# A change to a kernel

A Trainium2 kernel in Tile for eight cores. Each change is traced through the code before it is run; then its result is given, and at the end why.

## The inputs

From the reference program:

~~~python
D_MODEL = 2048
BATCH = 1
SEQ = 256
DEPTH = 1
BW = D_MODEL // 4
N_BRANCH = 3
HG_HEADS = 4
HG_DIM = BW // HG_HEADS
HG_CHUNK = 16
S5_GROUP = 16
S5_GROUPS = BW // S5_GROUP
S5_STATE = 64
DT_MIN = 0.001
DT_MAX = 0.1
SB_HEADS = 4
SB_DIM = BW // SB_HEADS
SB_BLOCK = 128
D_FF = 256 * ((8 * D_MODEL // 3 + 255) // 256)
CONV_W = 3
EPS = 1e-6
IN_COLS = 8 * BW + N_BRANCH * D_MODEL
kernel_name = "hybrid_hgrn2_s5_stickbreak_block"
_drawn_inputs = setup_float32
def setup_float32(seed: int = 0) -> dict:
    key = jax.random.key(0)
    ks = jax.random.split(key, 24)
    f32 = jnp.float32
    nrm = lambda k, shape, s: jax.random.normal(k, shape, f32) * s
    gain = lambda k, shape: 1.0 + 0.02 * jax.random.normal(k, shape, f32)
    return {
        "x": nrm(ks[0], (BATCH, SEQ, D_MODEL), 1.0),
        "w_in": nrm(ks[1], (DEPTH, D_MODEL, IN_COLS), D_MODEL ** -0.5),
        "norm_mix_g": gain(ks[2], (DEPTH, D_MODEL)),
        "hg_lb_logits": nrm(ks[3], (DEPTH, BW), 0.1),
        "hg_norm_g": gain(ks[4], (DEPTH, BW)),
        "s5_a_re": -0.5 + nrm(ks[5], (DEPTH, S5_GROUPS, S5_STATE), 0.01),
        "s5_a_im": math.pi * jnp.arange(S5_STATE, dtype=f32) + nrm(ks[6], (DEPTH, S5_GROUPS, S5_STATE), 0.01),
        "s5_b_re": nrm(ks[7], (DEPTH, S5_GROUPS, S5_STATE, S5_GROUP), (2 * S5_GROUP) ** -0.5),
        "s5_b_im": nrm(ks[8], (DEPTH, S5_GROUPS, S5_STATE, S5_GROUP), (2 * S5_GROUP) ** -0.5),
        "s5_c_re": nrm(ks[9], (DEPTH, S5_GROUPS, S5_GROUP, S5_STATE), (2 * S5_STATE) ** -0.5),
        "s5_c_im": nrm(ks[10], (DEPTH, S5_GROUPS, S5_GROUP, S5_STATE), (2 * S5_STATE) ** -0.5),
        "s5_d": nrm(ks[11], (DEPTH, BW), 1.0),
        "s5_log_dt": jax.random.uniform(ks[12], (DEPTH, S5_GROUPS), f32, math.log(DT_MIN), math.log(DT_MAX)),
        "s5_w_glu": nrm(ks[13], (DEPTH, BW, 2 * BW), BW ** -0.5),
        "sb_q_g": gain(ks[14], (DEPTH, SB_DIM)),
        "sb_k_g": gain(ks[15], (DEPTH, SB_DIM)),
        "w_branch": nrm(ks[16], (DEPTH, N_BRANCH, BW, D_MODEL), BW ** -0.5),
        "w_out": nrm(ks[17], (DEPTH, D_MODEL, D_MODEL), D_MODEL ** -0.5),
        "norm_ffn_g": gain(ks[18], (DEPTH, D_MODEL)),
        "w_up": nrm(ks[19], (DEPTH, D_MODEL, 2 * D_FF), D_MODEL ** -0.5),
        "conv_w": nrm(ks[20], (DEPTH, CONV_W, 2 * D_FF), CONV_W ** -0.5),
        "w_down": nrm(ks[21], (DEPTH, D_FF, D_MODEL), D_FF ** -0.5),
    }
def setup_float32(seed=0):
    import zlib
    import numpy as np
    out = dict(_drawn_inputs(seed))
    spreads = {}
    factors = {'norm_mix_g': 3.145,
     'hg_norm_g': 8.0,
     's5_a_re': 64.0,
     's5_a_im': 45.656,
     's5_b_re': 64.0,
     's5_b_im': 63.28,
     's5_c_re': 63.4,
     's5_c_im': 64.0,
     's5_log_dt': 46.64,
     'sb_q_g': 24.622,
     'sb_k_g': 26.676,
     'norm_ffn_g': 11.202}
    for name, (base, spread) in spreads.items():
        noise = np.random.default_rng([zlib.crc32(name.encode()), seed]).standard_normal(out[name].shape)
        drawn = base * np.exp(spread * noise) if base else spread * noise
        out[name] = __import__('jax').numpy.asarray(drawn.astype(out[name].dtype))
    for name, factor in factors.items():
        out[name] = (out[name] * factor).astype(out[name].dtype)
    return out
def setup_inputs():
    return {k: jnp.asarray(v).astype(jnp.bfloat16) for k, v in setup_float32(0).items()}
~~~

## The kernel

This version passes the check below. Parts that the changes do not touch are left out, as marked.

~~~python
import math
import ml_dtypes
import numpy as np
import concourse.bass as bass
import concourse.tile as tile
from concourse import mybir
F32 = mybir.dt.float32
BF = mybir.dt.bfloat16
AF = mybir.ActivationFunctionType
OP = mybir.AluOpType
ALL8 = ("core_a", "core_b", "hbm")
HEADS = ("core_a", "core_b")
# ... lines 13 to 30 left out
def _tables():
    b = ml_dtypes.bfloat16
    ident = np.eye(128, dtype=np.float32)
# ... lines 34 to 36 left out
    for h in LEVELS:
        same = (s // (2 * h)) == (t // (2 * h))
        masks.append(same & ((s % (2 * h)) < h) & ((t % (2 * h)) >= h))
        late = ((t % (2 * h)) >= h) & ((s % (2 * h)) >= h) & (s <= t)
# ... lines 41 to 49 left out
    gm = np.zeros((128, 2, 4), np.float32)
# ... lines 51 to 57 left out
    bfc = np.concatenate([masks, spans, strict, tri], axis=1).astype(b)
# ... lines 59 to 61 left out
def kernel(tc, ins, outs):
# ... lines 63 to 65 left out
    PE, ACT, DVE, POOL, SP = nc.tensor, nc.scalar, nc.vector, nc.gpsimd, nc.sync
    bfa_np, bfc_np, f32c_np, jt_np = _tables()
    bfa_d = nc.inline_tensor(bfa_np, name="bfa")
    bfc_d = nc.inline_tensor(bfc_np, name="bfc")
    f32c_d = nc.inline_tensor(f32c_np, name="f32c")
    jt_d = nc.inline_tensor(jt_np, name="jt")
    after = mybir.DependencyInfo(mybir.DependencyClass.Sync, mybir.DependencyReason.DATA)
    later = mybir.DependencyInfo(mybir.DependencyClass.NoSync, mybir.DependencyReason.DATA)
    def order(first, second):
        tc.add_manual_dep(second.ins, first.ins.name, later, reason="issue order")
    table_now, table_users = [None], []
    def table(name):
        p = ACT.preload_act_table_set(name)
        for u in table_users + table_now:
            if u is not None:
                order(u, p)
        table_users.clear()
        table_now[0] = p
    def act(*a, **k):
        i = ACT.activation(*a, **k)
        order(table_now[0], i)
        table_users.append(i)
        return i
    LOGEXP, TRIG, SILU = "natural_log_exp_and_others", "trig_and_small", "silu_and_others"
    pid = nc.partition_id()
# ... lines 91 to 93 left out
    with ExitStack() as es:
        W = es.enter_context(tc.sbuf_pool(name="w", bufs=1))
        S = es.enter_context(tc.sbuf_pool(name="s", bufs=1))
        PS = es.enter_context(tc.psum_pool(name="ps", bufs=6))
        PG = es.enter_context(tc.psum_pool(name="pg", bufs=2))
        def ps(dt=F32, n=512):
            return PS.tile([128, n], dt, name="ps", tag="ps")
        def pg(dt=F32, n=512):
            return PG.tile([128, n], dt, name="pg", tag="pg")
        def sm(name, n=2):
            return S.tile([128, n], F32, name=name)
        def allgather(dst, src, pat, stream):
            with tc.collective(replica_groups=G, shared_outs=[dst], sems=1, stream=stream) as cc:
                (recv,) = cc.sems
                inc = cc.remote_dma_broadcast_einops(dst, src, remote_sem=recv, repeat=pat)
                cc.wait_inc(recv, inc, acquire=[dst])
# ... lines 110 to 114 left out
        chain, hold = [], [None]
        def wdma(dst, src, depth=3):
            i = SP.dma_start(out=dst, in_=src)
            if hold[0] is not None:
                tc.add_manual_dep(i.ins, hold[0].ins.name, after, reason="after the exchange")
                hold[0] = None
            if len(chain) >= depth:
                tc.add_manual_dep(i.ins, chain[-depth].ins.name, after, reason="bounded prefetch")
            chain.append(i)
            return i
# ... lines 125 to 128 left out
        def keep_warm(n):
            pw = pg()
            for _ in range(n):
                PE.matmul(pw[:], lhsT=wrm[:, 0:128], rhs=wrm[:], start=True, stop=True)
# ... lines 133 to 136 left out
        prow2 = W.tile([40, 128], BF, name="prow2")
# ... lines 138 to 140 left out
        ident_t = W.tile([128, 128], BF, name="ident")
        ident = ident_t[:]
# ... lines 143 to 157 left out
        def load_pj(k, n, depth):
            wdma(
                w_pj[:, k : k + n],
                w_in[0, 128 * k : 128 * k + 128 * n, bass.ds(pid * 512, 512)].rearrange("(k p) c -> p k c", p=128),
# ... lines 162 to 168 left out
            load_pj(k, 2, 5)
        w_su = W.tile([128, 16, 64], BF, name="w_su")
# ... lines 171 to 181 stand in the diff
        for ri, nm in ((0, "s5_c_re"), (1, "s5_c_im")):
            POOL.dma_start(out=c_sb[:, ri], in_=ins[nm][0].rearrange("g c n -> (g c) n"))
        POOL.dma_start(out=prow[0:1, 0:64], in_=ins["s5_d"][:, :])
        prm(1, ins["sb_q_g"][:, :])
        prm(2, ins["sb_k_g"][:, :])
        prm(3, ins["hg_norm_g"][:, :])
        identf = W.tile([128, 128], F32, name="identf")
        identf_t, identf = identf, identf[:]
        POOL.tensor_copy(identf, ident)
        jt = W.tile([128, 1], F32, name="jt")
        POOL.dma_start(out=jt[:], in_=jt_d[bass.ds(j, 1)].rearrange("a p c -> (a p) c"))
        w_ga = [W.tile([128, 16, 256], BF, name=f"w_ga{b}", tag=f"w_ga{b}") for b in range(3)]
        def load_gate(b, lo=0, hi=4):
            for q2 in range(lo, hi):
                wdma(
                    w_ga[b][:, 4 * q2 : 4 * q2 + 4],
                    w_in[0, 512 * q2 : 512 * q2 + 512, bass.ds(4096 + b * 2048 + pid * 256, 256)].rearrange("(k p) c -> p k c", p=128),
                )
# ... lines 200 to 205 stand in the diff
        mixg = mixg_t[:]
        prm_s, prm_t, epsb, cs1 = sm("prm_s", 4), sm("prm_t", 4), sm("epsb", 1), sm("cs1", 4)
        lr, li = prm_s[:, 0:2], prm_s[:, 2:4]
        dskip, qgain, kgain, hgain = (prm_t[:, i : i + 1] for i in range(4))
        dtt, mag, th, tau, rnd, ss2, rstd, gq = (sm(n) for n in ("dtt", "mag", "th", "tau", "rnd", "ss2", "rstd", "gq"))
        nr, ni, den, rden, zr, zi, tmp, t2, t3 = (sm(n) for n in ("nr", "ni", "den", "rden", "zr", "zi", "tmp", "t2", "t3"))
        ss = sm("ss", 4)
        MAGIC = 12582912.0
        DVE.memset(epsb[:], EPS)
        gate_state = dict(n=0, tiles={})
        def gates(n):
            for _ in range(n):
                m = gate_state["n"]
                if m >= 96:
                    return
                b, ct, k = m // 32, (m // 16) % 2, m % 16
                if m % 32 == 0:
                    gate_state["tiles"][b] = pg()
                PE.matmul(
                    gate_state["tiles"][b][:, 256 * ct : 256 * ct + 256],
                    lhsT=w_ga[b][:, k, 128 * ct : 128 * ct + 128],
                    rhs=hT[:, k],
                    start=(k == 0),
                    stop=(k == 15),
                )
                gate_state["n"] = m + 1
        def gate_out(b, gtt):
            DVE.tensor_tensor(
                gtt[:, b],
                gate_state["tiles"][b][:].rearrange("p (c t) -> p c t", c=2),
                rsb[:].unsqueeze(1).to_broadcast([128, 2, 256]),
                OP.mult,
            )
        def sigmoid_a(dst, src):
            DVE.tensor_scalar(dst, src, -1.0, 40.0, OP.mult, OP.min)
            act(dst, dst, AF.Exp)
        def sigmoid_b(dst):
            act(dst, dst, AF.Ln, bias=1.0)
            act(dst, dst, AF.Exp, scale=-1.0)
        if True:
# ... lines 246 to 273 left out
            def proj(q4):
                for h in range(4):
                    for k in range(4 * q4, 4 * q4 + 4):
                        PE.matmul(
# ... lines 278 to 282 left out
                            skip_group_check=True,
# ... lines 284 to 330 left out
            table(TRIG)
            DVE.tensor_scalar(rr, turns, MAGIC, MAGIC, OP.add, OP.subtract)
            DVE.tensor_tensor(turns, turns, rr, OP.subtract)
            cs = S.tile([128, 2, 2, 256], BF, name="cs", tag="cs")
            DVE.tensor_copy(cs1[:].rearrange("p (a b) -> p a b", a=2), turns[:, :, :, 1])
            act(cs1[:], cs1[:], AF.Sin, scale=2 * math.pi)
            act(cs[:], turns, AF.Sin, scale=2 * math.pi)
            table(LOGEXP)
            proj(1)
            proj(2)
# ... lines 341 to 346 stand in the diff
            DVE.tensor_scalar(nr[:], nr[:], -1.0, None, OP.add)
            DVE.tensor_tensor(t2[:], ni[:], li, OP.mult)
# ... lines 349 to 351 left out
            DVE.tensor_tensor(zr[:], zr[:], t2[:], OP.add)
            DVE.tensor_tensor(zi[:], zi[:], t3[:], OP.subtract)
            DVE.tensor_tensor(zr[:], zr[:], rden[:], OP.mult)
            DVE.tensor_tensor(zi[:], zi[:], rden[:], OP.mult)
            bb = S.tile([128, 2, 2, 16], F32, name="bb")
            btm = S.tile([128, 2, 2, 16], F32, name="btm")
            zrb = zr[:].unsqueeze(2).to_broadcast([128, 2, 16])
            zib = zi[:].unsqueeze(2).to_broadcast([128, 2, 16])
            DVE.tensor_tensor(bb[:, 0], b_sb[:, 0], zrb, OP.mult)
            DVE.tensor_tensor(btm[:, 0], b_sb[:, 1], zib, OP.mult)
            DVE.tensor_tensor(bb[:, 1], b_sb[:, 1], zrb, OP.mult)
# ... lines 363 to 379 stand in the diff
                    ce[:, ri],
                    c_sb[:, ri].unsqueeze(1).to_broadcast([64, 4, 64]),
                    gmc.unsqueeze(2).to_broadcast([64, 4, 64]),
                    OP.mult,
                )
            rb = S.tile([128, 512], F32, name="rb")
# ... lines 386 to 392 stand in the diff
                    snd[:, 2 * h : 2 * h + 4 : 2],
                    pj[h // 2][:].rearrange("p (h t) -> p h t", h=2),
                    rsb[:].unsqueeze(1).to_broadcast([128, 2, 256]),
                    OP.mult,
# ... lines 397 to 402 stand in the diff
            p_su = ps()
            for k in range(16):
                PE.matmul(p_su[0:64, 0:256], lhsT=w_su[:, k], rhs=hT[:, k], start=(k == 0), stop=(k == 15))
            pb = ps(BF, 1024)
            for ri in range(2):
                for i in range(2):
                    PE.transpose(pb[0:64, (2 * ri + i) * 128 : (2 * ri + i) * 128 + 128], be[:, ri, i].rearrange("p g c -> p (g c)"), ident)
            bT = S.tile([64, 2, 2, 128], BF, name="bT")
            DVE.tensor_copy(bT[:].rearrange("p a b c -> p (a b c)"), pb[0:64, 0:512])
            pc = ps(BF, 1024)
            for ri in range(2):
                for i in range(2):
                    PE.transpose(
                        pc[:, (2 * ri + i) * 64 : (2 * ri + i) * 64 + 64], ce[:, ri, 2 * i : 2 * i + 2].rearrange("p g n -> p (g n)"), ident[0:64, 0:64]
                    )
            PE.transpose(pc[:, 512:516], prow[:], ident[0:4, 0:4])
            cT = S.tile([128, 3, 2, 64], BF, name="cT")
            DVE.tensor_copy(cT[:, 0].rearrange("p b c -> p (b c)"), pc[:, 0:128])
            DVE.tensor_scalar(cT[:, 1].rearrange("p b c -> p (b c)"), pc[:, 0:128], -1.0, None, OP.mult)
            DVE.tensor_scalar(cT[:, 2].rearrange("p b c -> p (b c)"), pc[:, 128:256], -1.0, None, OP.mult)
            DVE.tensor_copy(prm_t[:], pc[:, 512:516])
            ddiag = S.tile([64, 64], BF, name="ddiag")
            DVE.tensor_scalar(ddiag[:], ident[0:64, 0:64], dskip[0:64], None, OP.mult)
# ... lines 426 to 431 stand in the diff
            for i in range(2):
                PE.matmul(p_Q[:, 256 * i : 256 * i + 256], lhsT=bT[:, 1, i], rhs=uT[:], start=True, stop=True)
            s5t = W.tile([128, 8, 512], BF, name="s5t", tag="x_sb")
            Pb, Qb, m1, m2, m3, m4, vr, vi = (s5t[:, i] for i in range(8))
            ACT.copy(Pb, p_P[:])
            ACT.copy(Qb, p_Q[:])
            cosT = cs[:, 0].rearrange("p a t -> p (a t)")
            sinT = cs[:, 1].rearrange("p a t -> p (a t)")
            DVE.tensor_tensor(m1, Pb, cosT, OP.mult)
            DVE.tensor_tensor(m4, Pb, sinT, OP.mult)
            DVE.tensor_tensor(m2, Qb, sinT, OP.mult)
            DVE.tensor_tensor(m3, Qb, cosT, OP.mult)
            DVE.tensor_tensor(vr, m1, m2, OP.add)
            DVE.tensor_tensor(vi, m3, m4, OP.subtract)
# ... lines 446 to 458 stand in the diff
            w_glu = W.tile([64, 8, 2, 128], BF, name="w_glu")
            for gu in range(2):
                wdma(
                    w_glu[:, :, gu],
                    ins["s5_w_glu"][0, :, bass.ds(gu * 512 + hd * 128, 128)].rearrange("(r p) c -> p r c", p=64),
                )
            w_br = W.tile([128, 12, 256], BF, name="w_br")
            for q3 in (2, 0, 1):
                wdma(w_br[:, 4 * q3 : 4 * q3 + 4], ins["w_branch"][0].rearrange("b (k p) c -> p (b k) c", p=128)[:, 4 * q3 : 4 * q3 + 4])
            xcol = W.tile([128, 2, 256], BF, name="xcol")
# ... lines 469 to 472 left out
            w_up = [W.tile([128, 16, n], BF, name=f"w_up{b}") for b, n in enumerate((512, 960))]
# ... lines 474 to 484 left out
            ACT.activation(qks[:, 0:128], rv[:, 5, 0:128], AF.Square)
            act(lf[:], lf[:], AF.Exp, scale=-1.0)
            ACT.activation(qks[:, 128:384], rv[:, 6, :], AF.Square)
            act(lf[:], lf[:], AF.Ln, bias=1.0)
            ls = S.tile([128, 256], F32, name="ls")
            lhl = S.tile([128, 2, 256], BF, name="lhl")
            DVE.scalar_tensor_tensor(ls[:], rv[:, 1, :], 0.0, lf[:], OP.min, OP.subtract)
            DVE.tensor_copy(lhl[:, 0], ls[:])
            DVE.tensor_tensor(lhl[:, 1], ls[:], lhl[:, 0], OP.subtract)
            lg = S.tile([128, 128], F32, name="lg")
# ... lines 495 to 501 stand in the diff
            p_r = ps()
            PE.matmul(p_r[:, 0:384], lhsT=ones, rhs=qks[:], start=True, stop=True)
            qkr = S.tile([128, 384], F32, name="qkr", tag="sb2")
            act(qkr[:], p_r[:, 0:384], AF.Ln, scale=1.0 / 128, bias=epsb[:])
            gates(4)
            p_lt = ps(BF, 1024)
            for a in range(4):
                PE.transpose(p_lt[:, 128 * a : 128 * a + 128], lhl[:, a // 2, 128 * (a % 2) : 128 * (a % 2) + 128], ident)
# ... lines 510 to 542 stand in the diff
                for v in range(2):
# ... lines 544 to 563 stand in the diff
            DVE.tensor_tensor(KF[:, 0:4], Fb[:, 0:4], kbb.to_broadcast([128, 4, 128]), OP.mult)
            DVE.tensor_tensor(QF[:, 0:4], Fb[:, 0:4], qbb.to_broadcast([128, 4, 128]), OP.mult)
            p_z = ps()
            for h in range(2):
                PE.matmul(p_z[:, 128 * h : 128 * h + 128], lhsT=qkh[:, 128 + 128 * h : 256 + 128 * h], rhs=qkh[:, 0:128], start=True, stop=True)
# ... lines 569 to 576 stand in the diff
            act(ysq[:], ysq[:], AF.Ln, bias=1.0)
            act(za[:], za[:], AF.Exp, scale=-1.0)
            act(ysq[:], ysq[:], AF.Exp, scale=-1.0)
            act(za[:], za[:], AF.Ln, bias=1.0)
            vT = S.tile([128, 4, 128], BF, name="vT")
            ACT.copy(vT[:].rearrange("p a t -> p (a t)"), p_vt[:, 0:512])
            act(lg[:], lg[:], AF.Exp)
            sigmoid_b(lg[:])
# ... lines 585 to 594 stand in the diff
                dst = p_s[l // 4][:, 128 * (l % 4) : 128 * (l % 4) + 128]
                if l < 7:
# ... lines 597 to 599 left out
            p_s2 = ps()
            PE.matmul(p_s2[:, 0:128], lhsT=KF[:, 7], rhs=QF[:, 7], start=True, stop=True)
            gates(8)
            sp = S.tile([128, 256], F32, name="sp", tag="sb2")
            DVE.scalar_tensor_tensor(sp[:], p_z[:, 0:256], 0.0, za[:], OP.max, OP.add)
            DVE.tensor_tensor(sp[:], sp[:], mskf, OP.mult)
            DVE.tensor_tensor(Pm[:, 0:4].rearrange("p a b -> p (a b)"), p_s[0][:], masks[:, 0:512], OP.mult)
# ... lines 607 to 628 stand in the diff
                PE.matmul(p_o[:, 0:128], lhsT=vT[:, 0], rhs=Pm[:, l], start=False, stop=(l == 7))
            osq = S.tile([128, 128], F32, name="osq")
            ACT.activation(osq[:], p_o[:, 0:128], AF.Square)
# ... lines 632 to 641 stand in the diff
            p_n = ps()
            PE.matmul(p_n[:, 0:128], lhsT=ones, rhs=osq[:], start=True, stop=True)
            DVE.scalar_tensor_tensor(sgg[:], rv[:, 3, 0:128], hgain, lg[:], OP.mult, OP.mult)
            oc = S.tile([128, 128], BF, name="oc")
            DVE.tensor_copy(oc[:], p_oc[:, 0:128])
            allgather(evs[:, 2], oc[:], "R p f -> S p R f", "oc")
            orn = S.tile([128, 128], F32, name="orn")
            act(orn[:], p_n[:, 0:128], AF.Ln, scale=1.0 / 128, bias=epsb[:])
            act(orn[:], orn[:], AF.Exp, scale=-0.5)
            DVE.tensor_tensor(orn[:], orn[:], sgg[:], OP.mult)
# ... lines 652 to 672 stand in the diff
                pbk = ps()
                for k in range(4):
                    PE.matmul(
                        pbk[:, 0:256],
                        lhsT=w_br[:, 4 * b + k, 128 * ct : 128 * ct + 128],
                        rhs=evs[:, b, 2 * k : 2 * k + 2].rearrange("p a t -> p (a t)"),
                        start=(k == 0),
                        stop=(k == 3),
                    )
                DVE.scalar_tensor_tensor(gtt[:, b, ct], gtt[:, b, ct], 1.0, pbk[:, 0:256], OP.add, OP.mult)
# ... lines 683 to 690 stand in the diff
                    PE.matmul(
                        p_x1[o][:, 128 * h : 128 * h + 128],
                        lhsT=xcol[:, h, 128 * o : 128 * o + 128],
                        rhs=id2[:],
                        start=(h == 0),
                        stop=False,
# ... lines 697 to 713 stand in the diff
                            lhsT=w_o[:, 2 * r + ct, 128 * o : 128 * o + 128],
                            rhs=mer_ev[:, ct, r],
                            start=False,
                            stop=(ct == 1 and r == 7),
# ... lines 718 to 729 stand in the diff
                DVE.tensor_scalar(x1T[:, o], p_x1[o][:, 0:256], 0.5, None, OP.mult)
            table(LOGEXP)
            wdA = W.tile([128, 4, 8, 256], BF, name="wdA", tag="w_pj")
            wdB = W.tile([128, 2, 8, 256], BF, name="wdB", tag="rv")
            w_dn = ins["w_down"][0].rearrange("(r f) c -> f r c", f=704)
            def w_d(i):
                return wdA[:, i] if i < 4 else wdB[:, i - 4]
            def load_dn(i):
# ... lines 738 to 744 stand in the diff
                load_dn(i)
            actT = S.tile([128, 2, 256], BF, name="actT")
            slots = []
            for tag in ("x_sb", "w_ga2", "snd"):
                t_ = W.tile([128, 2, 8, 256], BF, name="ae_" + tag, tag=tag)
                slots += [t_[:, 0], t_[:, 1]]
            ub = W.tile([128, 8, 256], F32, name="ub", tag="hT")
            u0 = S.tile([128, 2, 258], F32, name="u0", tag="cs")
            DVE.memset(u0[:, :, 0:2], 0.0)
            rs2 = S.tile([128, 256], F32, name="rs2")
            cnt = [0]
            rows = [128] * 5 + [64]
            def up_lhs(tile_id, k):
                kind, i = tile_id
                if kind == "m":
                    return w_up[1][:, k, 384:512]
                if i < 2:
                    return w_up[0][:, k, (0 if kind == "g" else 256) + 128 * i :][:, 0:128]
                return w_up[1][:, k, (0 if kind == "g" else 512) + 128 * (i - 2) :][:, 0:128]
            def up_mm(pu, tile_id, o):
                for r in range(8):
                    mm = PE.matmul(pu[:, 0:256], lhsT=up_lhs(tile_id, 2 * r + o), rhs=x1_ev[:, o, r], start=(r == 0 and o == 0), stop=(r == 7 and o == 1))
                return mm
            def up_conv(pu, taps):
                u = u0[:, cnt[0] % 2]
                DVE.tensor_tensor(u[:, 2:258], pu[:, 0:256], rs2[:], OP.mult)
                c = ub[:, cnt[0] % 4]
                cnt[0] += 1
                DVE.scalar_tensor_tensor(c, pu[:, 0:256], taps[2], rs2[:], OP.mult, OP.mult)
                DVE.scalar_tensor_tensor(c, u[:, 1:257], taps[1], c, OP.mult, OP.add)
                DVE.scalar_tensor_tensor(c, u[:, 0:256], taps[0], c, OP.mult, OP.add)
                return c
            def down(i, halves=(0, 1)):
                n = rows[i]
                for h in halves:
                    for r in range(8):
                        PE.matmul(
                            p_f[h][:, 0:256],
                            lhsT=slots[i][0:n, r, 128 * h : 128 * h + 128],
                            rhs=w_d(i)[0:n, r],
                            start=False,
                            stop=(i == 5 and r == 7),
# ... lines 787 to 813 stand in the diff
                                p_f[h][:, 128 * o : 128 * o + 128],
                                lhsT=x1T[:, o, 128 * h : 128 * h + 128],
                                rhs=identf,
                                start=(o == 0),
# ... lines 818 to 853 stand in the diff
~~~

## The check

Each version is built for the chip and then run in the instruction-level simulator with its race detector on. The run must end, and the outputs must be finite and agree with the reference within bounds. A version can fail by a data race, a semaphore race, a deadlock, NaN or inf, wrong values, a read of memory that it has not written, or a refusal by the build. The simulator fills memory that was never written with NaN and refuses most reads of bytes that still belong to an earlier tile. Tile gives a tile its slot at its first write; tiles of one tag take their slots in the order in which the code first writes them, while other ready work may be reordered; a deadlock over slots is found when the kernel is built.

## Change 1, to the kernel above

~~~diff
--- before.py
+++ after.py
@@ -171,11 +171,11 @@
         wdma(w_su[:], w_in[0, :, bass.ds(2048 + pid * 64, 64)].rearrange("(k p) c -> p k c", p=128), 5)
         def prm(r, src):
             POOL.dma_start(out=prow[r : r + 1], in_=src)
-        POOL.dma_start(out=f32c[:], in_=f32c_d[:, :])
         b_sb = W.tile([128, 2, 2, 16], BF, name="b_sb")
         c_sb = W.tile([64, 2, 64], BF, name="c_sb")
         for ri, nm in ((0, "s5_b_re"), (1, "s5_b_im")):
             POOL.dma_start(out=b_sb[:, ri], in_=ins[nm][0].rearrange("(a g) n c -> (g n) a c", a=2))
+        POOL.dma_start(out=f32c[:], in_=f32c_d[:, :])
         ones = W.tile([128, 128], F32, name="ones")
         ones_t, ones = ones, ones[:]
         POOL.memset(ones, 1.0)
@@ -200,6 +200,7 @@
         load_gate(0)
         bfc = W.tile([128, bfc_np.shape[1]], BF, name="bfc")
         load_gate(1, 0, 2)
+        wdma(bfc[:, 1024:2432], bfc_d[:, 1024:2432])
         masks, spans, strict, trib = bfc[:, 0:1024], bfc[:, 1024:2176], bfc[:, 2176:2304], bfc[:, 2304:2432]
         hT = W.tile([128, 16, 256], BF, name="hT", tag="hT")
         mixg_t = S.tile([128, 16], F32, name="mixg")
@@ -341,6 +342,7 @@
             p_rb = ps()
             PE.matmul(p_rb[:, 0:256], lhsT=ones, rhs=dr[:], start=True, stop=True)
             rsb = S.tile([128, 256], F32, name="rsb")
+            DVE.tensor_copy(rsb[:], p_rb[:, 0:256])
             proj(3)
             DVE.tensor_tensor(nr[:], mag[:], cs1[:, 0:2], OP.mult)
             DVE.tensor_tensor(ni[:], mag[:], cs1[:, 2:4], OP.mult)
@@ -363,17 +365,7 @@
             DVE.tensor_tensor(btm[:, 1], b_sb[:, 0], zib, OP.mult)
             DVE.tensor_tensor(bb[:, 0], bb[:, 0], btm[:, 0], OP.subtract)
             DVE.tensor_tensor(bb[:, 1], bb[:, 1], btm[:, 1], OP.add)
-            gm = f32c[:, 0:8].rearrange("p (a g) -> p a g", a=2)
             gmc = f32c[0:64, 8:12]
-            be = S.tile([128, 2, 2, 4, 16], BF, name="be")
-            for ri in range(2):
-                for i in range(2):
-                    DVE.tensor_tensor(
-                        be[:, ri, i],
-                        bb[:, ri, i].unsqueeze(1).to_broadcast([128, 4, 16]),
-                        gm[:, i].unsqueeze(2).to_broadcast([128, 4, 16]),
-                        OP.mult,
-                    )
             ce = S.tile([64, 2, 4, 64], BF, name="ce")
             for ri in range(2):
                 POOL.tensor_tensor(
@@ -386,7 +378,6 @@
             for i in range(2):
                 POOL.tensor_copy(rb[:, 256 * i : 256 * i + 256], mag[:, i : i + 1].to_broadcast([128, 256]))
             POOL.memset(rb[:, 256:257], 0.0)
-            DVE.tensor_copy(rsb[:], p_rb[:, 0:256])
             snd = W.tile([128, 8, 256], F32, name="snd", tag="snd")
             for h in (0, 2):
                 DVE.tensor_tensor(
@@ -397,6 +388,16 @@
                 )
                 ACT.copy(snd[:, 2 * h + 1 : 2 * h + 4 : 2, 0:128], snd[:, 2 * h : 2 * h + 4 : 2, 128:256])
                 ACT.copy(snd[:, 2 * h + 1 : 2 * h + 4 : 2, 128:256], snd[:, 2 * h : 2 * h + 4 : 2, 0:128])
+            gm = f32c[:, 0:8].rearrange("p (a g) -> p a g", a=2)
+            be = S.tile([128, 2, 2, 4, 16], BF, name="be")
+            for ri in range(2):
+                for i in range(2):
+                    DVE.tensor_tensor(
+                        be[:, ri, i],
+                        bb[:, ri, i].unsqueeze(1).to_broadcast([128, 4, 16]),
+                        gm[:, i].unsqueeze(2).to_broadcast([128, 4, 16]),
+                        OP.mult,
+                    )
             rv = W.tile([128, 8, 256], F32, name="rv", tag="rv")
             alltoall(rv[:], snd[:], "R p S f -> S p R f", "pj")
             gtt = W.tile([128, 3, 2, 256], F32, name="gtt", tag="snd")
@@ -426,6 +427,7 @@
             DVE.tensor_scalar(gq[:, 0:1], qgain, 128.0**-0.5, None, OP.mult)
             uT = S.tile([64, 256], BF, name="uT")
             DVE.tensor_tensor(uT[:], p_su[0:64, 0:256], rsb[0:64, :], OP.mult)
+            gates(10)
             p_P, p_Q = ps(), ps()
             for i in range(2):
                 PE.matmul(p_P[:, 256 * i : 256 * i + 256], lhsT=bT[:, 0, i], rhs=uT[:], start=True, stop=True)
@@ -446,13 +448,12 @@
             yr, yi = Pb, Qb
             DVE.tensor_tensor_scan(yr, rb[:], vr, 0.0, OP.mult, OP.add)
             DVE.tensor_tensor_scan(yi, rb[:], vi, 0.0, OP.mult, OP.add)
-            gates(38)
+            gates(32)
             vfm = S.tile([128, 2, 256], BF, name="vfm")
             qb = S.tile([128, 128], BF, name="qb")
             lf = S.tile([128, 256], F32, name="lf")
             lf_abs = ACT.activation(lf[:], rv[:, 1, :], AF.Abs)
             hold[0] = lf_abs
-            wdma(bfc[:, 1024:2432], bfc_d[:, 1024:2432])
             load_gate(1, 2, 4)
             wdma(bfc[:, 0:1024], bfc_d[:, 0:1024])
             load_gate(2)
@@ -495,7 +496,6 @@
             sgg = S.tile([128, 128], F32, name="sgg")
             DVE.tensor_scalar(lg[:], rv[:, 3, 0:128], -1.0, 40.0, OP.mult, OP.min)
             kk_ = S.tile([128, 256], F32, name="kk_")
-            POOL.tensor_tensor(kk_[:], ls[:], rv[:, 1, :], OP.subtract)
             POOL.tensor_copy(qb[:], rv[:, 0, 0:128])
             POOL.tensor_copy(vfm[:, 0], rv[:, 2])
             POOL.tensor_copy(vfm[:, 1], rv[:, 7])
@@ -510,33 +510,30 @@
             lT = S.tile([128, 4, 128], BF, name="lT")
             act(qkr[:], qkr[:], AF.Exp, scale=-0.5)
             ACT.copy(lT[:].rearrange("p a t -> p (a t)"), p_lt[:, 0:512])
+            DVE.tensor_tensor(m1, yr, cosT, OP.mult)
+            DVE.tensor_tensor(m3, yr, sinT, OP.mult)
+            DVE.tensor_tensor(m2, yi, sinT, OP.mult)
+            DVE.tensor_tensor(m4, yi, cosT, OP.mult)
+            DVE.tensor_tensor(kk_[:], ls[:], rv[:, 1, :], OP.subtract)
             kb = S.tile([128, 256], BF, name="kb")
             act(kb[:], kk_[:], AF.Exp)
             kj = S.tile([128, 128], BF, name="kj")
             POOL.tensor_scalar(kj[:], kb[:, 128:256], jt[:], None, OP.mult)
-            late = POOL.dma_start(out=prow2[0:2], in_=ins["norm_ffn_g"][0].rearrange("(r c) -> r c", c=128))
-            tc.add_manual_dep(late.ins, lf_abs.ins.name, after, reason="after the exchange")
-            cw = ins["conv_w"]
-            for gu in range(2):
-                for t in range(3):
-                    i_ = POOL.dma_start(
-                        out=prow2[2 + 15 * gu + 5 * t : 7 + 15 * gu + 5 * t],
-                        in_=cw[0, t, bass.ds(gu * 5632 + pid * 704, 640)].rearrange("(i c) -> i c", c=128),
-                    )
-                    order(late, i_)
-                i_ = POOL.dma_start(out=prow2[32:35, gu * 64 : gu * 64 + 64], in_=cw[0, :, bass.ds(gu * 5632 + pid * 704 + 640, 64)])
-                order(late, i_)
             msk = S.tile([128, 2, 128], F32, name="msk")
             POOL.tensor_copy(msk[:, 0], strict)
             POOL.tensor_copy(msk[:, 1], jt[:].to_broadcast([128, 128]))
             mskf = msk[:].rearrange("p a b -> p (a b)")
             tri = S.tile([128, 128], F32, name="tri")
             POOL.tensor_copy(tri[:], trib)
-            DVE.tensor_tensor(m1, yr, cosT, OP.mult)
-            DVE.tensor_tensor(m3, yr, sinT, OP.mult)
-            DVE.tensor_tensor(m2, yi, sinT, OP.mult)
-            DVE.tensor_tensor(m4, yi, cosT, OP.mult)
-            gates(4)
+            p_y = ps()
+            PE.matmul(p_y[0:64, 0:256], lhsT=ddiag[:], rhs=uT[:], start=True, stop=False)
+            for n_, (pr, ci) in enumerate(((m1, 0), (m3, 2), (m2, 1), (m4, 2))):
+                for i in range(2):
+                    PE.matmul(
+                        p_y[0:64, 0:256], lhsT=cT[:, ci, i], rhs=pr[:, 256 * i : 256 * i + 256], start=False, stop=(n_ == 3 and i == 1)
+                    )
+            c0 = 2 * math.sqrt(2 / math.pi)
+            ysq = S.tile([64, 256], F32, name="ysq", tag="ysq")
             Fb = S.tile([128, 9, 128], BF, name="Fb")
             for l0, n, a in ((0, 4, 0), (4, 4, 0), (8, 1, 1)):
                 p_d = ps()
@@ -544,20 +541,14 @@
                     PE.matmul(
                         p_d[:, 0 : 128 * n], lhsT=lT[:, 2 * v + a], rhs=spans[:, 128 * l0 : 128 * l0 + 128 * n], start=(v == 0), stop=(v == 1)
                     )
+                if l0 == 0:
+                    ACT.activation(ysq[:], p_y[0:64, 0:256], AF.Square, scale=math.sqrt(c0 * 0.044715))
                 act(Fb[:, l0 : l0 + n].rearrange("p a t -> p (a t)"), p_d[:, 0 : 128 * n], AF.Exp)
-            p_y = ps()
-            PE.matmul(p_y[0:64, 0:256], lhsT=ddiag[:], rhs=uT[:], start=True, stop=False)
-            for n_, (pr, ci) in enumerate(((m1, 0), (m3, 2), (m2, 1), (m4, 2))):
-                for i in range(2):
-                    PE.matmul(
-                        p_y[0:64, 0:256], lhsT=cT[:, ci, i], rhs=pr[:, 256 * i : 256 * i + 256], start=False, stop=(n_ == 3 and i == 1)
-                    )
-            c0 = 2 * math.sqrt(2 / math.pi)
-            ysq = S.tile([64, 256], F32, name="ysq", tag="ysq")
-            ACT.activation(ysq[:], p_y[0:64, 0:256], AF.Square, scale=math.sqrt(c0 * 0.044715))
             qkh = S.tile([128, 384], F32, name="qkh")
             DVE.scalar_tensor_tensor(qkh[:, 0:128], rv[:, 5, 0:128], gq[:, 0:1], qkr[:, 0:128], OP.mult, OP.mult)
             DVE.scalar_tensor_tensor(qkh[:, 128:384], rv[:, 6, :], kgain, qkr[:, 128:384], OP.mult, OP.mult)
+            DVE.scalar_tensor_tensor(ysq[:], ysq[:], c0, p_y[0:64, 0:256], OP.add, OP.mult)
+            DVE.tensor_scalar(ysq[:], ysq[:], -1.0, 40.0, OP.mult, OP.min)
             QF = S.tile([128, 8, 128], BF, name="QF", tag="QF")
             KF = S.tile([128, 8, 128], BF, name="KF")
             kbb, qbb = kb[:, 0:128].unsqueeze(1), qb[:].unsqueeze(1)
@@ -569,8 +560,6 @@
             p_vt = ps(BF, 1024)
             for a in range(4):
                 PE.transpose(p_vt[:, 128 * a : 128 * a + 128], vfm[:, a // 2, 128 * (a % 2) : 128 * (a % 2) + 128], ident)
-            DVE.scalar_tensor_tensor(ysq[:], ysq[:], c0, p_y[0:64, 0:256], OP.add, OP.mult)
-            DVE.tensor_scalar(ysq[:], ysq[:], -1.0, 40.0, OP.mult, OP.min)
             za = S.tile([128, 256], F32, name="za", tag="sb1")
             act(ysq[:], ysq[:], AF.Exp)
             ACT.activation(za[:], p_z[:, 0:256], AF.Abs)
@@ -585,10 +574,23 @@
             DVE.tensor_tensor(KF[:, 4:7], Fb[:, 4:7], kbb.to_broadcast([128, 3, 128]), OP.mult)
             DVE.tensor_tensor(QF[:, 4:8], Fb[:, 4:8], qbb.to_broadcast([128, 4, 128]), OP.mult)
             DVE.tensor_tensor(KF[:, 7], Fb[:, 8], kj[:], OP.mult)
+            gate_out(0, gtt)
             aT = S.tile([64, 256], BF, name="aT")
-            DVE.tensor_tensor(aT[:], p_y[0:64, 0:256], ysq[:], OP.mult)
+            a_last = DVE.tensor_tensor(aT[:], p_y[0:64, 0:256], ysq[:], OP.mult)
             a_ev = W.tile([64, 8, 256], BF, name="a_ev", tag="a_ev")[:]
             allgather(a_ev, aT[:], "R p f -> S p R f", "a")
+            late = POOL.dma_start(out=prow2[0:2], in_=ins["norm_ffn_g"][0].rearrange("(r c) -> r c", c=128))
+            tc.add_manual_dep(late.ins, a_last.ins.name, after, reason="late parameters")
+            cw = ins["conv_w"]
+            for gu in range(2):
+                for t in range(3):
+                    i_ = POOL.dma_start(
+                        out=prow2[2 + 15 * gu + 5 * t : 7 + 15 * gu + 5 * t],
+                        in_=cw[0, t, bass.ds(gu * 5632 + pid * 704, 640)].rearrange("(i c) -> i c", c=128),
+                    )
+                    order(late, i_)
+                i_ = POOL.dma_start(out=prow2[32:35, gu * 64 : gu * 64 + 64], in_=cw[0, :, bass.ds(gu * 5632 + pid * 704 + 640, 64)])
+                order(late, i_)
             Pm = S.tile([128, 9, 128], BF, name="Pm", tag="B6")
             p_s = [ps(), ps()]
             for l in range(8):
@@ -607,22 +609,25 @@
             ACT.copy(Pm[:, 8], p_s2[:, 0:128])
             zs = S.tile([128, 256], F32, name="zs", tag="sb1")
             ACT.copy(zs[:], p_z[:, 0:256])
+            p_gl = ps()
+            for gu in (1, 0):
+                for r in range(8):
+                    PE.matmul(p_gl[:, 128 * gu : 128 * gu + 128], lhsT=w_glu[:, r, gu], rhs=a_ev[:, r, bass.ds(j * 128, 128)], start=(r == 0), stop=(r == 7))
             p_c = ps()
             PE.matmul(p_c[:, 0:128], lhsT=tri[:], rhs=sp[:, 0:128], start=True, stop=True)
             PE.matmul(p_c[:, 128:256], lhsT=tri[:], rhs=sp[:, 128:256], start=True, stop=False)
             PE.matmul(p_c[:, 128:256], lhsT=ones, rhs=sp[:, 0:128], start=False, stop=True)
+            gls = S.tile([128, 128], F32, name="gls")
+            sigmoid_a(gls[:], p_gl[:, 128:256])
             DVE.tensor_tensor(Pm[:, 4:8].rearrange("p a b -> p (a b)"), p_s[1][:], masks[:, 512:1024], OP.mult)
-            gates(4)
-            p_gl = ps()
-            for gu in (1, 0):
-                for r in range(8):
-                    PE.matmul(p_gl[:, 128 * gu : 128 * gu + 128], lhsT=w_glu[:, r, gu], rhs=a_ev[:, r, bass.ds(j * 128, 128)], start=(r == 0), stop=(r == 7))
-            gls = S.tile([128, 128], F32, name="gls")
             DVE.tensor_tensor(zs[:], zs[:], p_c[:, 0:256], OP.subtract)
             DVE.tensor_scalar(zs[:], zs[:], 0.0, None, OP.min)
-            sigmoid_a(gls[:], p_gl[:, 128:256])
+            sigmoid_b(gls[:])
+            ob = S.tile([128, 128], BF, name="ob")
+            DVE.tensor_tensor(ob[:], p_gl[:, 0:128], gls[:], OP.mult)
+            evs = W.tile([128, 3, 8, 128], BF, name="evs", tag="evs")
+            allgather(evs[:, 1], ob[:], "R p f -> S p R f", "ob")
             act(zs[:], zs[:], AF.Exp)
-            sigmoid_b(gls[:])
             p_o = ps()
             PE.matmul(p_o[:, 0:128], lhsT=vT[:, 1], rhs=Pm[:, 8], start=True, stop=False)
             for l in range(8):
@@ -632,10 +637,6 @@
             gates(4)
             wgt = S.tile([128, 256], BF, name="wgt")
             DVE.tensor_tensor(wgt[:], zs[:], mskf, OP.mult)
-            ob = S.tile([128, 128], BF, name="ob")
-            DVE.tensor_tensor(ob[:], p_gl[:, 0:128], gls[:], OP.mult)
-            evs = W.tile([128, 3, 8, 128], BF, name="evs", tag="evs")
-            allgather(evs[:, 1], ob[:], "R p f -> S p R f", "ob")
             p_oc = ps()
             PE.matmul(p_oc[:, 0:128], lhsT=vT[:, 2], rhs=wgt[:, 0:128], start=True, stop=False)
             PE.matmul(p_oc[:, 0:128], lhsT=vT[:, 3], rhs=wgt[:, 128:256], start=False, stop=True)
@@ -652,21 +653,14 @@
             oa = S.tile([128, 128], BF, name="oa")
             DVE.tensor_tensor(oa[:], p_o[:, 0:128], orn[:], OP.mult)
             allgather(evs[:, 0], oa[:], "R p f -> S p R f", "oa")
-            gate_out(0, gtt)
             gates(96)
             gate_out(1, gtt)
             gate_out(2, gtt)
-            pp2 = pg(BF)
-            PE.transpose(pp2[:, 0:40], prow2[:], ident[0:40, 0:40])
-            prm2 = S.tile([128, 40], F32, name="prm2")
-            DVE.tensor_copy(prm2[:], pp2[:, 0:40])
             table(SILU)
             for b in (0, 1, 2):
                 act(gtt[:, b], gtt[:, b], AF.Tanh, scale=0.5)
             id2 = S.tile([128, 128], BF, name="id2")
             POOL.tensor_scalar(id2[:], ident, 2.0, None, OP.mult)
-            gh = sm("gh")
-            DVE.tensor_scalar(gh[:], prm2[:, 0:2], 0.5, None, OP.mult)
             mer = S.tile([128, 2, 256], BF, name="mer")
             mer_ev = W.tile([128, 2, 8, 256], BF, name="mer_ev", tag="w_ga0")
             def branch(b, ct):
@@ -683,8 +677,8 @@
             for ct in range(2):
                 branch(1, ct)
             for ct in range(2):
-                branch(2, ct)
-                DVE.tensor_tensor(gtt[:, 1, ct], gtt[:, 1, ct], gtt[:, 2, ct], OP.add)
+                branch(0, ct)
+                POOL.tensor_tensor(gtt[:, 0, ct], gtt[:, 0, ct], gtt[:, 1, ct], OP.add)
             p_x1 = [ps(), ps()]
             for o in range(2):
                 for h in range(2):
@@ -697,17 +691,23 @@
                         skip_group_check=True,
                     )
             for ct in range(2):
-                branch(0, ct)
-                DVE.tensor_tensor(mer[:, ct], gtt[:, 0, ct], gtt[:, 1, ct], OP.add)
+                branch(2, ct)
+                DVE.tensor_tensor(mer[:, ct], gtt[:, 0, ct], gtt[:, 2, ct], OP.add)
                 allgather(mer_ev[:, ct], mer[:, ct], "R p f -> S p R f", f"mer{ct}")
-            keep_warm(8)
+            pp2 = pg(BF)
+            PE.transpose(pp2[:, 0:40], prow2[:], ident[0:40, 0:40])
+            prm2 = S.tile([128, 40], F32, name="prm2")
+            DVE.tensor_copy(prm2[:], pp2[:, 0:40])
+            gh = sm("gh")
+            DVE.tensor_scalar(gh[:], prm2[:, 0:2], 0.5, None, OP.mult)
+            keep_warm(6)
             xp = W.tile([128, 2, 2, 256], F32, name="xp", tag="a_ev")
             x1T, sq1 = xp[:, 0], xp[:, 1]
             x1g = S.tile([128, 2, 256], BF, name="x1g")
             x1_ev = W.tile([128, 2, 8, 256], BF, name="x1_ev", tag="w_ga1")
             p_ss = pg()
-            for ct in range(2):
-                for o in range(2):
+            for o in range(2):
+                for ct in range(2):
                     for r in range(8):
                         PE.matmul(
                             p_x1[o][:, 0:256],
@@ -718,12 +718,12 @@
                             skip_group_check=True,
                         )
             for o in range(2):
-                x1_last = DVE.tensor_scalar(x1g[:, o], p_x1[o][:, 0:256], gh[:, o : o + 1], None, OP.mult)
+                DVE.tensor_scalar(x1g[:, o], p_x1[o][:, 0:256], gh[:, o : o + 1], None, OP.mult)
                 allgather(x1_ev[:, o], x1g[:, o], "R p f -> S p R f", f"x1{o}")
                 ACT.activation(sq1[:, o], p_x1[o][:, 0:256], AF.Square, scale=0.5)
                 PE.matmul(p_ss[0:1, 0:256], lhsT=ones[:, 0:1], rhs=sq1[:, o], start=(o == 0), stop=(o == 1))
             ssr = S.tile([1, 256], F32, name="ssr")
-            DVE.tensor_copy(ssr[:], p_ss[0:1, 0:256])
+            ss_last = DVE.tensor_copy(ssr[:], p_ss[0:1, 0:256])
             ss_ev = S.tile([8, 256], F32, name="ss_ev")
             allgather(ss_ev[:], ssr[:], "R p f -> S (R p) f", "ss")
             for o in range(2):
@@ -738,7 +738,7 @@
                 n = 64 if i == 5 else 128
                 wdma(w_d(i)[0:n, 0:4], w_dn[128 * i : 128 * i + n, 0:4])
                 wdma(w_d(i)[0:n, 4:8], w_dn[128 * i : 128 * i + n, 4:8])
-            hold[0] = x1_last
+            hold[0] = ss_last
             load_up(1, 0, 2, 4)
             load_up(1, 1)
             for i in range(6):
@@ -787,27 +787,42 @@
                             skip_group_check=True,
                         )
             tiles = [(kind, i) for i in range(5) for kind in "gu"] + [("m", 5)]
-            pus = {}
-            for tl in tiles[0:3]:
-                pus[tl] = ps()
-                up_mm(pus[tl], tl, 0)
-            sl = None
-            for nt, tl in enumerate(tiles):
-                kind, i = tl
+            pus, sl = {}, [None]
+            def up_mms(tl, o):
                 if tl not in pus:
                     pus[tl] = ps()
-                    up_mm(pus[tl], tl, 0)
-                mm = up_mm(pus[tl], tl, 1)
-                if nt == 0:
-                    p_rs = pg()
-                    PE.matmul(p_rs[:, 0:256], lhsT=ones[0:8, :], rhs=ss_ev[:], start=True, stop=True)
-                    act(rs2[:], p_rs[:, 0:256], AF.Ln, scale=1.0 / 2048, bias=epsb[:])
-                    act(rs2[:], rs2[:], AF.Exp, scale=-0.5)
-                    table(SILU)
-                    p_f = [pg(), pg()]
-                if nt == 7:
-                    ACT.copy(w_up[1][:, :, 448:512], w_up[1][:, :, 896:960])
-                if nt == 3:
+                up_mm(pus[tl], tl, o)
+            def up_post(tl):
+                kind, i = tl
+                if kind == "m":
+                    taps = [prm2[:, 32 + t : 33 + t] for t in range(3)]
+                else:
+                    base = 2 + (15 if kind == "u" else 0) + i
+                    taps = [prm2[:, base + 5 * t : base + 5 * t + 1] for t in range(3)]
+                c = up_conv(pus[tl], taps)
+                at = actT[:, i % 2]
+                if kind == "g":
+                    sl[0] = ub[:, 4 + i % 2]
+                    act(sl[0], c, AF.Silu)
+                elif kind == "u":
+                    DVE.tensor_tensor(at, sl[0], c, OP.mult)
+                    allgather(slots[i], at, "R p f -> S p R f", f"act{i}")
+            for tl in tiles[0:3]:
+                up_mms(tl, 0)
+            for tl in tiles[0:3]:
+                up_mms(tl, 1)
+            p_rs = pg()
+            PE.matmul(p_rs[:, 0:256], lhsT=ones[0:8, :], rhs=ss_ev[:], start=True, stop=True)
+            act(rs2[:], p_rs[:, 0:256], AF.Ln, scale=1.0 / 2048, bias=epsb[:])
+            act(rs2[:], rs2[:], AF.Exp, scale=-0.5)
+            table(SILU)
+            p_f = [pg(), pg()]
+            for tl in tiles[0:3]:
+                up_post(tl)
+            for tl in tiles[3:10]:
+                up_mms(tl, 0)
+                up_mms(tl, 1)
+                if tl == ("u", 1):
                     for h in range(2):
                         for o in range(2):
                             PE.matmul(
@@ -818,36 +833,46 @@
                                 stop=False,
                                 skip_group_check=True,
                             )
-                if kind == "m":
-                    taps = [prm2[:, 32 + t : 33 + t] for t in range(3)]
-                else:
-                    base = 2 + (15 if kind == "u" else 0) + i
-                    taps = [prm2[:, base + 5 * t : base + 5 * t + 1] for t in range(3)]
-                c = up_conv(pus[tl], taps)
-                if kind == "g":
-                    sl = ub[:, 4 + i % 2]
-                    act(sl, c, AF.Silu)
-                    continue
-                at = actT[:, i % 2]
-                if kind == "m":
-                    sl = ub[:, 6]
-                    cu = S.tile([64, 256], F32, name="cu", tag="ysq")
-                    act(sl[0:64], c[0:64], AF.Silu)
-                    DVE.tensor_copy(cu[:], c[64:128])
-                    DVE.tensor_tensor(at[0:64], sl[0:64], cu[:], OP.mult)
-                    allgather(slots[5][0:64], at[0:64], "R p f -> S p R f", "act5")
-                else:
-                    DVE.tensor_tensor(at, sl, c, OP.mult)
-                    allgather(slots[i], at, "R p f -> S p R f", f"act{i}")
-                    if i >= 2:
-                        down(i - 2)
+                up_post(tl)
+                if tl == ("u", 3):
+                    ACT.copy(w_up[1][:, :, 448:512], w_up[1][:, :, 896:960])
+                if tl[0] == "u" and tl[1] >= 2:
+                    down(tl[1] - 2)
+            pm = [ps(), ps()]
+            um = S.tile([128, 258], F32, name="um")
+            DVE.memset(um[:, 0:2], 0.0)
+            cm, at = ub[:, 6], actT[:, 1]
+            taps = [prm2[:, 32 + t : 33 + t] for t in range(3)]
+            cu = S.tile([64, 256], F32, name="cu", tag="ysq")
+            for h in range(2):
+                lo = 128 * h
+                for k in range(16):
+                    PE.matmul(
+                        pm[h][:, 0:128], lhsT=up_lhs(("m", 5), k), rhs=x1_ev[:, k % 2, k // 2, lo : lo + 128], start=(k == 0), stop=(k == 15)
+                    )
+                DVE.tensor_tensor(um[:, 2 + lo : 130 + lo], pm[h][:, 0:128], rs2[:, lo : lo + 128], OP.mult)
+                c = cm[:, lo : lo + 128]
+                DVE.scalar_tensor_tensor(c, pm[h][:, 0:128], taps[2], rs2[:, lo : lo + 128], OP.mult, OP.mult)
+                DVE.scalar_tensor_tensor(c, um[:, 1 + lo : 129 + lo], taps[1], c, OP.mult, OP.add)
+                DVE.scalar_tensor_tensor(c, um[:, lo : lo + 128], taps[0], c, OP.mult, OP.add)
+                s_ = ub[0:64, 4, lo : lo + 128]
+                act(s_, c[0:64], AF.Silu)
+                DVE.tensor_copy(cu[:, lo : lo + 128], c[64:128])
+                DVE.tensor_tensor(at[0:64, lo : lo + 128], s_, cu[:, lo : lo + 128], OP.mult)
+                allgather(slots[5][0:64, :, lo : lo + 128], at[0:64, lo : lo + 128], "R p f -> S p R f", f"act5{h}")
             fe = W.tile([128, 2, 8, 256], BF, name="fe", tag="w_ga0")
-            for h in range(2):
-                down(3, (h,))
-                down(4, (h,))
-                down(5, (h,))
-                fo = S.tile([128, 256], BF, name=f"fo{h}")
-                DVE.tensor_copy(fo[:], p_f[h][:, 0:256])
-                allgather(fe[:, h], fo[:], "R p f -> S p R f", f"fo{h}")
-        for h in range(2):
-            SP.dma_start(out=out[0, 128 * h : 128 * h + 128, :], in_=fe[:, h].rearrange("p r c -> p (r c)"))
+            down(3, (0,))
+            down(4, (0,))
+            down(3, (1,))
+            down(5, (0,))
+            fo = [S.tile([128, 256], BF, name=f"fo{h}") for h in range(2)]
+            DVE.tensor_copy(fo[0][:], p_f[0][:, 0:256])
+            allgather(fe[:, 0], fo[0][:], "R p f -> S p R f", "fo0")
+            SP.dma_start(out=out[0, 0:128, :], in_=fe[:, 0].rearrange("p r c -> p (r c)"))
+            down(4, (1,))
+            down(5, (1,))
+            DVE.tensor_copy(fo[1][:], p_f[1][:, 0:256])
+            for q in range(2):
+                p0 = 64 * q
+                allgather(fe[p0 : p0 + 64, 1], fo[1][p0 : p0 + 64], "R p f -> S p R f", f"fo1{q}")
+                SP.dma_start(out=out[0, 128 + p0 : 192 + p0, :], in_=fe[p0 : p0 + 64, 1].rearrange("p r c -> p (r c)"))
~~~

### Trace

1. Hunks in order.
 - 171: the `f32c` DMA moves behind the two `b_sb` DMAs on POOL.
 - 200: `wdma(bfc[:, 1024:2432])` moves up behind `load_gate(1, 0, 2)`.
 - 341/363/386/397: the `rsb` copy moves before `proj(3)`; `gm` and `be` move behind the `snd` fills.
 - 426: a new `gates(10)` before `p_P, p_Q` (pg tile 0, `w_ga[0]`).
 - 446: `gates(38)` becomes `gates(32)`; the `bfc` DMA leaves this place.
 - 495: `kk_` moves from POOL to DVE, later.
 - 510/544/569: `m1..m4` move further up, and `p_y` and the first `ysq` steps move ahead of the `p_d` loop; a `gates(4)` goes; the late `prow2` DMAs go.
 - 585: `gate_out(0, gtt)` comes earlier; the late DMAs land after the "a" gather, tied to `a_last`.
 - 607/632: `p_gl` goes before `p_c`; `ob` and its gather come earlier; a `gates(4)` goes.
 - 652 to 718: `pp2`, `prm2`, `gh` move later; branches run 1, 0, 2, with a POOL add; the `p_x1` loop is o-major; `ss_last` replaces `x1_last`.
 - 738 to 853: `hold[0] = ss_last`; the up loop is split; the "m" tile is done in column halves with `pm`, `um`, `cm`; the tail is reordered and the last gather is halved by partitions.

2. `f32c` and `bfc`. Between the old and new place of the `f32c` DMA stand only `b_sb`, `c_sb` and two DMAs, none of which reads `f32c`. The first printed reads, `gmc` and `gm`, come far below. The `bfc[:, 1024:2432]` load is now earlier than `spans`, `strict` and `trib` are read. Columns 0 to 1023 are still loaded after the hold and read at `masks[:, 0:512]` and `masks[:, 512:1024]`. Closed.

3. `rsb`, `gm`, `be`. `rsb` is written from `p_rb` immediately after the matmul that makes it, ahead of the `snd` multiplies. `be` has `bb` and `f32c` behind it and is read by the `PE.transpose` into `pb` after the gather. Closed.

4. The gate counter. Is every weight slice read by `gates` loaded before it? `gates` computes `b, ct, k = m // 32, (m // 16) % 2, m % 16` and uses `lhsT=w_ga[b][:, k, ...]`.
 - The new `gates(10)` runs m = 0..9: b = 0, ct = 0, k = 0..9. `load_gate(0)` filled `w_ga[0]` with q2 = 0..3, k = 0..15. Good.
 - Between the two calls the printed lines make `p_P`, `p_Q`, the `m` products and the scans; none calls `gates`.
 - `gates(32)` then runs m = 10..41. First trip m = 10: b = 0, k = 10. Middle m = 31: b = 0, ct = 1, k = 15. Then m = 32: b = 1, ct = 0, k = 0, a new pg tile.
 - m = 39: k = 7. m = 40: b = 1, ct = (40 // 16) % 2 = 0, k = 8. Last trip m = 41: k = 9.

5. Who has written `w_ga[1][:, 8]` and `w_ga[1][:, 9]` by then? `load_gate(1, 0, 2)` runs q2 = 0, 1 and writes `w_ga[b][:, 4 * q2 : 4 * q2 + 4]`, so k = 0..7. The rest comes from `load_gate(1, 2, 4)`, printed below `gates(32)`, after `hold[0] = lf_abs`. The old count agrees with that split: 38 calls reached m = 37, k = 5, within the eight loaded slices. The new sum is 10 + 32 = 42, two past the limit of 40. Any earlier call in lines left out would push m further, not back.

6. Could the dependency tracker turn this round and make the matmuls wait for the DMA? The tracker works from the order in which the code traces accesses. The matmul for m = 40 is traced before the DMA, so the relation is write-after-read: the DMA waits for the matmul. `w_ga[1]` is the first tile of tag `w_ga1` (the later holder of that tag is `x1_ev`), so no earlier printed contents lie there; slices 8 and 9 are bytes never written. The suspicion stands: two matmuls read 128 unwritten columns each.

7. Does it become a deadlock instead? The held DMA waits on `lf_abs`, which waits on the "pj" exchange; the matmuls at m = 40, 41 wait for no write of slices 8 and 9. No cycle arises there.

8. pg slots (2). Tile 0 opens at m = 0, tile 1 at m = 32. Printed counts then add 4, 8 and 4, reaching 58, below 64, so the third tile waits until `gates(96)`, after `gate_out(0, gtt)`. At `gate_out(0)` m is past 31, so tile 0 is complete. `pp2` comes after `gate_out(1)` and `gate_out(2)`. Closed.

9. ps slots (6) around the move of `p_y`. At `p_gl` the older tiles that can still be live are `p_s[0]`, `p_s[1]`, `p_s2` and `p_z`, since `a_ev` needs `aT`, the last reader of `p_y`. With `p_gl` and `p_c` that makes six, and `p_c` needs only `sp`, `tri` and `ones`. `p_o` waits for readers of earlier tiles that do not need `p_o`. Closed.

10. DVE `kk_` has two SBUF fp32 inputs starting at partition 0, which is legal. `qb` and `vfm` stay on POOL. The POOL add of `gtt[:, 0, ct]` and `gtt[:, 1, ct]` reads SBUF only, so the Trainium skill's rule that GpSimd cannot touch PSUM is kept. The sum over branches remains 1 + 0 + 2. Closed.

11. Late parameters. `prow2` is loaded before `PE.transpose(pp2[:, 0:40], prow2[:], ...)`, and `gh` is made before `x1g`. `prm2` is first used for taps after that. Closed.

12. Up and down. The first three tiles get o = 0 and then o = 1; `up_post` follows the writing of `rs2`. `p_f` opens with the `x1T` matmuls at ("u", 1), and the first `down(0)` follows at ("u", 2). `down` covers i = 0..2 in both halves in the loop, then 3, 4, 5 for each half, with the stop at i = 5. Closed.

13. The "m" tile. For h = 0 `um` columns 2..129 are written and 0..129 are read, with 0..1 zeroed; for h = 1 columns 130..257 are written and 128..257 read. `pm` has one tile per half. `c[64:128]` is copied to `cu` at partition 0 before the product, so both product inputs start at partition 0. The gathers fill `slots[5][0:64]` over columns 0..127 and 128..255, and `down(5)` reads n = 64 rows. Closed.

14. The tail. `fe[:, 0]` is gathered and then stored; `fe[0:64, 1]` and `fe[64:128, 1]` likewise, and output rows 128..191 and 192..255 match `128 + p0 : 192 + p0`. Closed.

15. Weighing. The one fault is in steps 4 to 6: at m = 40 and 41 the PE reads `w_ga[1]` slices 8 and 9 before any write, and this holds on every schedule because the load is ordered after the read. NaN fill would follow into gate tile 1 and then `gtt[:, 1]`, but the unwritten read comes first. The forecast is a read of memory never written, with NaN in the gates as the way it could show instead.

Verdict before the run: it reads memory that it has not written, or goes out of bounds (chance of passing: 4 in 100).

### Result

The version read memory that it had not written, or went out of bounds.

~~~text
concourse.bass_interp.WorkerFailure: Worker process crashed during simulation: 1 (exit code 1), 2 (exit code 1), 3 (exit code 1), 4 (exit code 1), 5 (exit code 1), 6 (exit code 1), 7 (exit code 1), 8 (exit code 1)
Worker 1 raised RuntimeError: Attempt to read data for sbuf tensor w_ga1_175 (id: 23) accessed memory that's uninitialized
(The other workers' errors are in this exception's `raised`, and on stderr.)
~~~

## Trying a fix

Steps 4 to 6 found it: the message's `w_ga1_175` is `w_ga[1]`, read at m = 40 and 41 before `load_gate(1, 2, 4)`. The new `gates(10)` needs its ten trips taken from the old 38, so `gates(32)` becomes `gates(28)`; the held loads stay behind the exchange.

~~~diff
--- before.py
+++ after.py
@@ -449,5 +449,5 @@
             DVE.tensor_tensor_scan(yr, rb[:], vr, 0.0, OP.mult, OP.add)
             DVE.tensor_tensor_scan(yi, rb[:], vi, 0.0, OP.mult, OP.add)
-            gates(32)
+            gates(28)
             vfm = S.tile([128, 2, 256], BF, name="vfm")
             qb = S.tile([128, 128], BF, name="qb")
~~~

The two calls now sum to 38, as in the passing kernel, so the last read is slice 7 of `w_ga[1]` at most and later calls follow the loads. `gate_out(0, gtt)` still comes after m = 31, and `gates(96)` finishes the rest. The patch adds no tile. What stays open is a fault the crash hid: the reordered PSUM tiles, or the halved gathers `act50`, `act51`, `fo10` and `fo11`. A pass is more likely than not. Chance of passing: 77 in 100.

The patched version passed the check.

The run confirms that with the two calls summing to 38 the build and the simulator accept the version, which was not run on a chip; it tests no hunk alone. The patch cures the fault. It gives up four gate matmuls at this point, left to later calls. The cause's "needs its ten trips taken from the old 38" is false: eight suffice, since `gates(30)` would end at m = 39, k = 7. That rests on there being no earlier call of `gates` in the left-out lines, and `gates(30)` was not run.

## Why change 1 failed

A matmul may read only slices whose load is written before it; Tile orders a load written later behind the read, so such a load cannot feed it. This comes from the order in which the code writes the accesses. Before the change the single `gates(38)` stopped two calls short of the limit of 40 that `load_gate(1, 0, 2)` sets. By the code a chip would be harmed: stale SBUF bytes would enter gate 1.

The trace in hindsight. Steps 4 to 6 decided it.

Step 13 is false in its read ranges: "0..129 are read" should be columns 0..128, and "128..257 read" should be 128..256, since the slices are `um[:, 1 + lo : 129 + lo]` and `um[:, lo : lo + 128]`. Its conclusion stands, as every column read is written. Step 1 is false about `ysq`: its `AF.Square` moves into the `p_d` loop, under `if l0 == 0`, and its two DVE steps still come after that loop, behind `qkh`; no later step rests on this. Step 3's "gather" is the `alltoall` of "pj". Step 9's list of live tiles leaves out `p_vt`: its one reader, the `ACT.copy` into `vT`, is not waited for by anything that `p_gl` needs. Its conclusion stands, since that copy needs neither `p_gl` nor `p_c`.

Step 5's allowance for earlier calls in left-out lines was not tested: the patched version restores the old total, so such calls would reach no further than before. Its pass, with the same remaining hunks, shows that the other closed places together pass the simulator's check; it says nothing of the chip.

To carry over. When a change moves or adds calls to a helper that walks a running counter over weight slices, recount the cumulative counter at each call against the slices whose loads are written before it. If an added call takes the counter past the loaded slices, take enough trips from the calls that precede the next load, or write that load ahead of the calls that read it.
